# A change to a kernel

A Trainium2 kernel in raw Bass. Each change is traced through the code before it is run; then its result is given, and at the end why.

## The inputs

From the reference program:

~~~python
D_MODEL = 1024
BATCH = 1
SEQ = 512
DEPTH = 2
N_MIXERS = 2
EXPAND = 2
D_INNER = EXPAND * D_MODEL
EPS = 1e-6
GLA_HEADS = 4
GLA_KEY_DIM = D_MODEL // 2
GLA_DK = GLA_KEY_DIM // GLA_HEADS
GLA_DV = D_INNER // GLA_HEADS
GLA_GATE_RANK = 16
GLA_GATE_TAU = 16.0
GLA_CHUNK = 64
GLA_IN = 2 * GLA_KEY_DIM + 2 * D_INNER + GLA_GATE_RANK
S5_GROUP = 16
S5_GROUPS = D_INNER // S5_GROUP
S5_STATE = 64
S5_DT_MIN = 1e-3
S5_DT_MAX = 1e-1
S5_IN = 2 * D_INNER
N_GLA = (DEPTH + 1) // 2
N_S5 = DEPTH // 2
DEPTH_2 = 1
N_META = 16
ROPE_THETA = 10000.0
BLOCK_Q = 128
MLA_HEADS = 8
MLA_Q_RANK = 256
MLA_KV_RANK = 128
MLA_NOPE_DIM = 64
MLA_ROPE_DIM = 32
MLA_QK_DIM = MLA_NOPE_DIM + MLA_ROPE_DIM
MLA_V_DIM = 64
DSA_HEADS = 8
DSA_HEAD_DIM = 64
IDX_HEADS = 8
IDX_DIM = 64
TOPK_MAX = 256
MIX_WIDTH = MLA_HEADS * MLA_V_DIM + DSA_HEADS * DSA_HEAD_DIM
C_IN = sum(IN_SIZES)
D_FF_RAW = -(-8 * D_MODEL // 3)
D_FF = -(-D_FF_RAW // 256) * 256
_drawn_inputs = setup_inputs
def setup_inputs(seed=0):
    out = dict(first_inputs(seed))
    for name, value in second_inputs(seed + 1).items():
        if name != "x":
            out[name + "_2"] = value
    return out
def setup_inputs(seed=0):
    import zlib
    import numpy as np
    out = dict(_drawn_inputs(seed))
    spreads = {}
    factors = {'gla_norm': 3.199,
     'gla_head_gain': 5.782,
     's5_norm': 8.0,
     's5_lam_re': 8.0,
     's5_log_dt': 2.708,
     's5_b_re': 3.427,
     's5_b_im': 3.424,
     's5_c_re': 3.442,
     's5_c_im': 3.415,
     's5_b_glu': 8.0,
     'final_norm': 3.691,
     'attn_norm_g_2': 3.568,
     'mla_q_norm_g_2': 8.0,
     'mla_kv_norm_g_2': 8.0,
     'ffn_norm_g_2': 3.735,
     'final_norm_g_2': 2.783}
    for name, (base, spread) in spreads.items():
        noise = np.random.default_rng([zlib.crc32(name.encode()), seed]).standard_normal(out[name].shape)
        drawn = base * np.exp(spread * noise) if base else spread * noise
        out[name] = __import__('jax').numpy.asarray(drawn.astype(out[name].dtype))
    for name, factor in factors.items():
        out[name] = (out[name] * factor).astype(out[name].dtype)
    return out
~~~

## The kernel

This version passes the check below. Parts that the changes do not touch are left out, as marked.

~~~python
import math
from contextlib import ExitStack
import numpy as np
import concourse.bass as bass
from concourse import mybir
F32 = mybir.dt.float32
I32 = mybir.dt.int32
U32 = mybir.dt.uint32
F32R = mybir.dt.float32r
ALU = mybir.AluOpType
ACT = mybir.ActivationFunctionType
AX_X = mybir.AxisListType.X
P = 128
# ... lines 14 to 21 left out
NPAIR = T // P
# ... lines 23 to 37 left out
NM = 16
T2 = T + NM
HALF = T2 // 2
TPAD = 640
WIDE_UNITS = 5 * 4
ACC_AT = (0, 144, 416, 816, 1344)
MH, MQR, MKR, MNOPE, MROPE, MV = 8, 256, 128, 64, 32, 64
MQK = MNOPE + MROPE
DH, DHD = 8, 64
TOPK = 128
# ... lines 48 to 58 left out
R_C, R_S, R_MC, R_MS, R_P, R_MP, C_CB, R_N = 0, 528, 1056, 1584, 2112, 2240, 2368, 2896
# ... lines 60 to 96 left out
        self.t, self.loads, self.slot = t, loads, t % 2
class Plan:
    def __init__(self):
        self.loads, self.tiles, self.last_use, self.value = [], {}, [], []
# ... lines 101 to 117 left out
def build(nc, a, out):
# ... lines 119 to 180 left out
    plan.tile("kk", ld)
# ... lines 182 to 196 left out
        plan.tile("ukn", ld)
    for _ in range(3):
        plan.tile("ukvv", ld)
# ... lines 200 to 205 left out
    tiles = plan.tiles
# ... lines 207 to 227 left out
    with ExitStack() as ctx:
# ... lines 229 to 342 left out
        PB, o = place("PB", [P, 6, TPAD], lo)
# ... lines 344 to 349 left out
        Km, o = place("Km", [P, MH, T2], u2_lo)
# ... lines 351 to 355 left out
        Vm, o = place("Vm", [P, 5, MH * MV], o)
# ... lines 357 to 363 left out
        mx, o = place("mx", [P, 6, 4], o)
        KR, o = place("KR", [P, T2], o)
# ... lines 366 to 380 left out
        CKh, o = place("CKh", [P, TPAD], o, F32R)
        CKl, o = place("CKl", [P, TPAD], o, F32R)
# ... lines 383 to 385 left out
        PT2 = [place("PT20", [P, 2, TPAD], o)[0], place("PT21", [P, 2, TPAD], pvr_off)[0]]
# ... lines 387 to 396 left out
        PS = ctx.enter_context(nc.psum_tensor("PS", [P, 4, 512], F32))
        PA = ctx.enter_context(nc.psum_tensor("PA", [P, 4, 512], F32))
# ... lines 399 to 401 left out
        tile_done = sem("tile_done")
        slot_free = [sem("slot_free0"), sem("slot_free1")]
# ... lines 404 to 440 left out
        def read_out(eng, tile):
            eng.wait_ge(slot_free[tile.slot], tile.t // 2 + 1)
        mt_in, mt_ps, mt_sb, rt_in, pad_zero = sem("mt_in"), sem("mt_ps"), sem("mt_sb"), sem("rt_in"), sem("pad_zero")
        ro_ps, ro_read, roped, kr_copied, pb_zero = sem("ro_ps"), sem("ro_read"), sem("roped"), sem("kr_copied"), sem("pb_zero")
        wi_ps, wi_ready, idx_ps, relu_ready, acc_used = (
            sem("wi_ps"), sem("wi_ready"), sem("idx_ps"), sem("relu_ready"), sem("acc_used"))
        score_ps, reduced, exp_ready, rsum_ready, p_ready = (
            sem("score_ps"), sem("reduced"), sem("exp_ready"), sem("rsum_ready"), sem("p_ready"))
        pT_ps, pT_sb, pv_out_ps, oa_ready = sem("pT_ps"), sem("pT_sb"), sem("pv_out_ps"), sem("oa_ready")
# ... lines 450 to 455 left out
        def keys(i):
            return NM + (i + 1) * P
        def scores(m, head):
            n = keys(PAIRS[m][1])
            if n <= 512:
                return PA[:, 2 * head + m % 2:2 * head + m % 2 + 1, 0:n]
            return PA[:, 2 * head:2 * head + 2, 0:n // 2]
        def split(ap, i):
            n = keys(i)
            return ap.rearrange("p (h n) -> p h n", h=1 if n <= 512 else 2)
        ROTATIONS = [(QI[:, j, :], 0, P, NM, R_C, tiles["qi"][j]) for j in range(4)]
# ... lines 467 to 474 stand in the diff
                 for c0, w in ([(0, keys(i))] if keys(i) <= 400 else [(0, keys(i) // 2), (keys(i) // 2, keys(i) // 2)])
                 for hp in range(4)]
        assert len(INDEX) == WIDE_UNITS
        PAIRS = []
        for i in range(NPAIR):
# ... lines 480 to 485 stand in the diff
        xt_dram = nc.dram_tensor("xt_rest", (D, T), F32, kind="Internal").ap()
        u_dram = nc.dram_tensor("u_by_block", (DI, T), F32, kind="Internal").ap()
        TWO_PI = 6.283185
        def by_block(ap):
            return ap.rearrange("p (n s) -> p s n", s=TB)
        def sn(ap):
            return ap.rearrange("p (s n) -> p s n", s=TB)
        def slot_view(n, shape, at=0, of=None):
            size = int(np.prod(shape))
            v = (ring if of is None else of)[:, n % NSLOT, at:at + size]
            return v.rearrange("p (k m) -> p k m", k=shape[0]) if len(shape) == 2 else v
        def parts_view(n, shape, at=0):
            return slot_view(n, shape, at, ring_hi), slot_view(n, shape, at, ring_lo)
        def both(pair, *index):
            return tuple(x[index] for x in pair)
# ... lines 501 to 543 left out
        def pe_program(pe):
            def weights_in(n):
                low_parts(pe, n)
            def open_tile(tile):
                weights_in(tile.loads[0])
                if tile.t >= 2:
                    pe.wait_ge(slot_free[tile.slot], tile.t // 2)
            def product(dst, w, x, start, stop):
                pe.matmul(dst, w[0], x[0], start=start, stop=False)
                pe.matmul(dst, w[0], x[1], start=False, stop=False)
                return pe.matmul(dst, w[1], x[0], start=False, stop=stop)
            def feature_tile(tile, weights, rhs, nk, width=T, rows=P, split=None, beside=None):
                open_tile(tile)
                for k in range(nk):
                    if split:
                        pe.wait_ge(xlo_ready, SPLITS[split][0] + k + 1)
                    w, x = weights(k), rhs(k)
                    if width == T:
                        m = product(PS[0:rows, 2 * tile.slot, 0:T], w, x, k == 0, k == nk - 1)
                    else:
                        for h in range(2):
                            m = product(PS[0:rows, 2 * tile.slot + h, 0:HALF], w, tuple(y[:, h * HALF:(h + 1) * HALF] for y in x),
                                        k == 0, k == nk - 1)
                    if k == nk - 1:
                        m.then_inc(tile_done, 1)
                    if beside:
                        beside(k)
            def pair_stage(stage, rhs, width=T, split=None, then=None, beside=None, between=None):
                first = tiles[stage][:2] if split else []
                for tile in first:
                    open_tile(tile)
                for k in range(KD if split else 0):
                    pe.wait_ge(xlo_ready, SPLITS[split][0] + k + 1)
                    for i, tile in enumerate(first):
                        w = parts_view(tile.loads[0], (KD, 2 * P))
                        m = product(PS[:, 2 * tile.slot, 0:T], both(w, slice(None), k, slice(i * P, (i + 1) * P)), rhs(k),
                                    k == 0, k == KD - 1)
                        if k == KD - 1:
                            m.then_inc(tile_done, 1)
                    if between:
                        between(k)
                for i, tile in enumerate(tiles[stage]):
                    if i >= len(first):
                        w = parts_view(tile.loads[0], (KD, 2 * P))
                        feature_tile(tile, lambda k: both(w, slice(None), k, slice((i % 2) * P, (i % 2 + 1) * P)), rhs, KD, width,
# ... lines 589 to 592 left out
            def single_stage(stage, rhs, split=None):
                for i, tile in enumerate(tiles[stage]):
                    w = parts_view(tile.loads[0], (KI, P))
                    feature_tile(tile, lambda k: both(w, slice(None), k), rhs, KI, split=split if i == 0 else None)
# ... lines 597 to 599 left out
            def token_stage(stage, x, ntiles, then=None):
                for i, tile in enumerate(tiles[stage]):
                    first = 2 * (i % ((ntiles + 1) // 2))
                    count = min(2, ntiles - first)
                    for j in range(2):
# ... lines 605 to 612 left out
                        else:
                            m.then_inc(tile_done, 1)
# ... lines 615 to 656 left out
            for i, tile in enumerate(first):
                for k in range(KD):
                    m = pe.matmul(PS[:, 2 * tile.slot, 0:T], wl[:, k, i * P:(i + 1) * P], HTh[:, k, :], start=False, stop=k == KD - 1)
                m.then_inc(tile_done, 1)
# ... lines 661 to 703 left out
            for tt in range(NPAIR):
                for h in range(GH):
# ... lines 706 to 712 left out
                    for e in range(4):
                        dst = PA[:, 2 + no % 2, e * P:(e + 1) * P]
# ... lines 715 to 740 left out
            def dense(stage, m, k0, k1):
# ... lines 742 to 755 left out
                if k1 == KD:
                    ins.then_inc(tile_done, 1)
# ... lines 758 to 873 left out
            def fin_rows():
                pe.wait_ge(rstd_ready, NORMS["attn"][1] + 1)
                for of, to in ((2, PA[:, 0:2, :]), (0, PA[:, 2:4, :])):
                    to = to.rearrange("p a b -> p (a b)")
                    for j, w in token_tiles(T2):
                        m = pe.matmul(to[:, j * P:j * P + w], st[0:w, of, j:j + 1].broadcast_to([w, P]),
# ... lines 880 to 882 left out
            def queries(k):
                return both(U2, slice(None), k, slice(NM, T2))
            def keyed(k):
                return both(U2, slice(None), k, slice(0, T2))
            def rotate(n):
                x, lo_row, hi_row, t0, c, tile = ROTATIONS[n]
                read_out(pe, tile)
# ... lines 890 to 893 left out
                width = T2 - t0
                rows = MQK if hi_row == MQK else P
# ... lines 896 to 901 left out
            def index_scores(n):
                i, hp, c0, w = INDEX[n]
                if n == 0:
                    pe.wait_ge(roped, FIRST_QS)
# ... lines 906 to 922 left out
            def ck_rows():
                pe.wait_ge(rstd_ready, NORMS["ck"][1] + 1)
                pe.wait_ge(ro_read, FIRST_QS)
                for name in ("cq", "ckv"):
                    at, width, place_ = CK_PARTS[name]
                    for j, w in token_tiles(width):
                        m = pe.matmul(place_()[:, j * P:j * P + w], rsc[0:w, at + j:at + j + 1].broadcast_to([w, P]),
# ... lines 930 to 938 left out
            w = parts_view(tiles["kk"][0].loads[0], (KD, KRW))
            feature_tile(tiles["kk"][0], lambda k: both(w, slice(None), k, slice(0, KKW)), keyed, KD, T2, KKW)
            rotate(2)
            feature_tile(tiles["ckv"][0], lambda k: both(w, slice(None), k, slice(KKW, KRW)), keyed, KD, T2)
            rotate(3)
            def head_weights(i):
                if i == 0:
                    rotate(4)
                    read_out(pe, tiles["ckv"][0])
                    read_out(pe, tiles["kk"][0])
                    for t in range(NPAIR):
                        m = pe.matmul(PS[:, 3, 384 + 8 * t:384 + 8 * t + 8], KR[MQK:MQK + 8, NM + t * P:NM + (t + 1) * P],
                                      con[MQK:MQK + 8, C_ID + MQK:C_ID + MQK + 8], start=True, stop=True)
# ... lines 952 to 971 left out
            pe.wait_ge(pad_zero, 2)
            def tokens(k, b):
                return U2hf[:, k * T2 + b * P:k * T2 + (b + 1) * P], U2lf[:, k * T2 + b * P:k * T2 + (b + 1) * P]
            token_stage("vs", tokens, 5, then=lambda i, j: rotate(FIRST_QS + 4 + 2 * i + j) if 2 * i + j < 5 else None)
            norm_applied(pe, "ck")
            w = parts_view(tiles["uqr"][0].loads[0], (2, MH * MQK))
            for i, tile in enumerate(tiles["uqr"]):
                feature_tile(tile, lambda k: both(w, slice(None), k, slice(MH * MNOPE + i * P, MH * MNOPE + (i + 1) * P)),
                             lambda k: both((CQh, CQl), slice(None), k), 2)
            for i, tile in enumerate(tiles["uqn"]):
                feature_tile(tile, lambda k: both(w, slice(None), k, slice(i * P, (i + 1) * P)),
# ... lines 983 to 1007 stand in the diff
                    before = p - 1 if keys(i) <= 512 else p
                    if before > 0:
                        pe.wait_ge(reduced, 2 * before)
                n = keys(i)
                for b in range(scores(p, 0).shape[1]):
                    w = n // scores(p, 0).shape[1]
                    ks = slice(b * w, (b + 1) * w)
                    qs = slice(i * P, (i + 1) * P)
                    for h in range(2):
                        r = slice(h * 64, h * 64 + 64)
                        dst = scores(p, h)[:, b, :]
                        if kind == "mla":
                            m = pe.matmul(dst, Qm[0:MQK, 2 * hp + h, qs], Km[0:MQK, 2 * hp + h, ks], start=True, stop=True)
# ... lines 1021 to 1036 stand in the diff
                kind, i, hp = PAIRS[p]
                pe.wait_ge(pT_sb, p + 1)
                if p >= 2:
                    pe.wait_ge(oa_ready, p - 1)
                vals = Vm if kind == "mla" else VS
                for j in range(i + 2):
                    for h in range(2):
# ... lines 1044 to 1050 stand in the diff
                    transposed(p - 2)
                if p >= 3:
                    with_values(p - 3)
            pair_stage("attn_out", lambda k: both((OAh, OAl), slice(None), k), split="oa")
            for i, tile in enumerate(tiles["ffn_up"]):
                open_tile(tile)
                w = parts_view(tile.loads[0], (2 * KD, P))
                for k, b in [(k, b) for k in range(KD) for b in range(2)] if i == 0 else [(k, b) for b in range(2) for k in range(KD)]:
                    if i == b == 0:
                        pe.wait_ge(xlo_ready, SPLITS["ffn"][0] + k + 1)
                    m = product(PS[:, 2 * tile.slot + b, :], both(w, slice(None), b * KD + k), both((U3h, U3l), slice(None), k),
# ... lines 1062 to 1064 left out
                m.then_inc(tile_done, 1)
# ... lines 1066 to 1074 left out
            for i, tile in enumerate(tiles["ffn_down"]):
                for j in range(2):
                    open_tile(tile) if j == 0 else weights_in(tile.loads[1])
                    w = parts_view(tile.loads[j], (11, P))
                    for k in range(11 * j, 11 * j + 11):
                        if i == 0:
                            pe.wait_ge(xlo_ready, SPLITS["h"][0] + k + 1)
                        m = product(PS[:, 2 * tile.slot, :], both(w, slice(None), k - 11 * j), (hfh(k), HFl[:, k, :]),
# ... lines 1083 to 1087 left out
                m.then_inc(tile_done, 1)
# ... lines 1089 to 1093 left out
        def act_program(act):
# ... lines 1095 to 1119 left out
            def output_squares(stage, name, src):
                for i, tile in enumerate(tiles[stage]):
                    split_weights(tile.loads[-1] + 1)
                    if i > 0:
                        read_out(act, tiles[stage][i - 1])
                        square(name, i - 1, src(i - 1), T)
                    act.wait_ge(tile_done, tile.t + 1)
                read_out(act, tiles[stage][-1])
# ... lines 1128 to 1130 left out
            def split_weights(upto):
                while done[0] <= min(upto, len(plan.loads) - 1):
                    n = done[0]
                    done[0] += 1
                    act.wait_ge(landed[n % NSLOT], plan.value[n])
                    act.activation(ring_hi[:, n % NSLOT, 0:plan.size[n]], ring[:, n % NSLOT, 0:plan.size[n]], ACT.Copy)\
                        .then_inc(whi_ready, 1)
            def high(name, i, src, dst):
                if name in VALS:
                    act.wait_ge(val_ready, VALS[name] + i + 1)
                act.activation(dst, src, ACT.Copy).then_inc(xhi_ready, 1)
            def high_normed(name, dst, width=T):
                for i in range(SPLITS[name][1]):
                    high(name, i, sq[:, i % 2, 0:width], dst(i))
            def evac(tile, dst, func=ACT.Copy, rows=P, **kw):
                split_weights(tile.loads[-1] + 1)
                act.wait_ge(tile_done, tile.t + 1)
                return act.activation(dst, PS[0:rows, 2 * tile.slot, 0:T], func, **kw).then_inc(slot_free[tile.slot], 1)
# ... lines 1149 to 1166 left out
            act.activation(pv[:], PA[:, 3, 3 * P:3 * P + PV_N], ACT.Copy).then_inc(pv_sb, 1)
            act.wait_ge(pv_sb, 1)
            def input_tile(k):
                act.wait_ge(xT_ps, k + 1)
                act.activation(XT[:, k, :], x_bank(k), ACT.Copy).then_inc(xT_odd, 1)
            def input_high(k):
                act.wait_ge(*((xT_odd, (k + 1) // 2) if k % 2 else (xT_even, k // 2 + 1)))
                act.activation(HTh[:, k, :], XT[:, k, :], ACT.Copy, scale=pv[:, PV_GLA + k:PV_GLA + k + 1]).then_inc(xhi_ready, 1)
# ... lines 1175 to 1204 left out
            def value(i):
                tile = tiles["gla_v"][i]
                split_weights(tile.loads[-1] + 1)
                act.wait_ge(tile_done, tile.t + 1)
# ... lines 1209 to 1211 left out
                m.then_inc(slot_free[tile.slot], 1)
# ... lines 1213 to 1256 left out
            def output_high(i):
                act.wait_ge(val_ready, VALS["o"] + i + 1)
                act.activation(by_pair(Oh[:, i, :]), O[:, :, i, :], ACT.Copy).then_inc(xhi_ready, 1)
# ... lines 1260 to 1267 left out
            for i in range(2):
                act.activation(PT[:, 4 * i:4 * i + 4, :].rearrange("p a b -> p (a b)"), PS[:, 1 + 2 * i, :], ACT.Copy).then_inc(pt_sb, 1)
# ... lines 1270 to 1273 left out
            for i, tile in enumerate(tiles["gla_out"]):
# ... lines 1275 to 1278 left out
                act.wait_ge(tile_done, tile.t + 1)
# ... lines 1280 to 1293 left out
            def part_tile(m):
                tile = tiles["glu_a"][m]
                n = KI + m
                act.wait_ge(tile_done, tile.t + 1)
                act.wait_ge(z_out[n % 2], 16 * (n // 2))
                act.activation(SZ5[n % 2], PS[:, 2 * tile.slot, :], ACT.Copy).then_inc(slot_free[tile.slot], 1)
# ... lines 1300 to 1305 left out
            def columns(b):
# ... lines 1307 to 1309 left out
                act.activation(CZ[:, b % 2, :], PS[:, 3, 0:2 * P], ACT.Copy).then_inc(cz_sb, 1)
# ... lines 1311 to 1320 left out
            def b_rows(b, h):
# ... lines 1322 to 1324 left out
                act.activation(WB[:, 4 * h:4 * h + 4, :], PS[:, 1, :].rearrange("p (g m) -> p g m", g=4), ACT.Copy).then_inc(wb_sb, 1)
# ... lines 1326 to 1340 left out
            def outputs_of(b):
# ... lines 1342 to 1344 left out
                act.activation(YB.rearrange("p (s g i) -> p s g i", s=TB, g=4), PA[:, 0, :].rearrange("p (g s i) -> p s g i", g=4, s=TB),
                               ACT.Copy).then_inc(y_sb, 1)
# ... lines 1347 to 1361 left out
            for b in range(NBATCH):
# ... lines 1363 to 1376 left out
                if b == GA + 1:
                    act.wait_ge(gelu_done, GA)
                    act.wait_ge(tile_done, tiles["s5_z"][-1].t + 1)
# ... lines 1380 to 1393 left out
            def last_out(m):
                split_weights(tiles["glu_a"][m].loads[0] + 1)
# ... lines 1396 to 1407 left out
            for i, tile in enumerate(tiles["s5_glu"]):
                split_weights(tile.loads[-1] + 1)
                read_out(act, tile)
# ... lines 1411 to 1417 left out
            def fin_parts(i):
                read_out(act, tiles["s5_out"][i])
                act.activation(U2h[:, i, NM:T2], XT[:, i, :], ACT.Copy, scale=g12[:, i:i + 1]).then_inc(xhi_ready, 1)
# ... lines 1421 to 1429 left out
            for i, tile in enumerate(tiles["s5_out"]):
                split_weights(tile.loads[-1] + 1)
                if i > 0:
                    fin_parts(i - 1)
                if i == 4:
                    act.wait_ge(mt_ps, 1)
                    act.activation(Mm[:], PA[:, 2, 0:KD * NM].rearrange("p (k m) -> p k m", k=KD), ACT.Copy).then_inc(mt_sb, 1)
                if i == 6:
                    act.wait_ge(mg_ready, 1)
                    act.activation(U2h[:, :, 0:NM], Mg[:], ACT.Copy).then_inc(mh_ready, 1)
                act.wait_ge(tile_done, tile.t + 1)
# ... lines 1441 to 1450 left out
            def wide(tile, dst, rows=slice(0, P)):
                split_weights(tile.loads[-1] + 1)
                act.wait_ge(tile_done, tile.t + 1)
                act.activation(dst.rearrange("p (h n) -> p h n", h=2), PS[rows, 2 * tile.slot:2 * tile.slot + 2, 0:HALF], ACT.Copy)\
                    .then_inc(slot_free[tile.slot], 1)
            for i, tile in enumerate(tiles["qi"]):
                evac(tile, QI[:, i, :])
            tile = tiles["kk"][0]
            split_weights(tile.loads[-1] + 1)
            act.wait_ge(tile_done, tile.t + 1)
            for h in range(2):
                m = act.activation(KI_[h * 64:h * 64 + 64, :].rearrange("p (h n) -> p h n", h=2),
                                   PS[0:64, 2 * tile.slot:2 * tile.slot + 2, 0:HALF], ACT.Copy)
            m.then_inc(ki_copied, 1)
            split_weights(tiles["cq"][0].loads[-1] + 1)
# ... lines 1466 to 1476 left out
            act.activation(WI[:], PS[:, 3, 384:384 + 8 * NPAIR].rearrange("p (i h) -> p i h", i=NPAIR), ACT.Copy, scale=8 ** -0.5)\
# ... lines 1478 to 1480 left out
            for tile in (*tiles["ckv"], *tiles["cq"]):
                read_out(act, tile)
# ... lines 1483 to 1495 left out
            for i, tile in enumerate(tiles["qs"]):
# ... lines 1497 to 1499 left out
                if i == 1:
                    high_normed("cq", lambda i: CQh[:, i, :])
                    high("ckv", 0, ssq[:, 0:T2], CKh[:, 0:T2])
            for i, tile in enumerate(tiles["ks"]):
                wide(tile, KS[:, i, :])
            for i, tile in enumerate(tiles["vs"]):
                split_weights(tile.loads[-1] + 1)
                act.wait_ge(tile_done, tile.t + 1)
# ... lines 1508 to 1552 stand in the diff
            split_weights(tiles["attn_out"][0].loads[0] + NSLOT - 1)
            def ffn_parts(i):
                read_out(act, tiles["attn_out"][i])
                act.activation(U3h[:, i, :], XT[:, i, :], ACT.Copy, scale=pv[:, PV_FFN + i:PV_FFN + i + 1]).then_inc(xhi_ready, 1)
                square("ffn", i, XT[:, i, :], T)
            for i, tile in enumerate(tiles["attn_out"]):
                split_weights(tile.loads[-1] + 1)
                if i > 0:
                    ffn_parts(i - 1)
                act.wait_ge(tile_done, tile.t + 1)
            ffn_parts(KD - 1)
            split_weights(tiles["ffn_up"][0].loads[-1] + 1)
            std("ffn", T, D)
            for i, tile in enumerate(tiles["ffn_up"]):
                split_weights(tile.loads[-1] + 1)
# ... lines 1568 to 1574 left out
            for i, tile in enumerate(tiles["ffn_down"]):
                split_weights(tile.loads[-1] + 1)
                if i > 0:
                    read_out(act, tiles["ffn_down"][i - 1])
                    square("fin2", i - 1, XT[:, i - 1, :], T)
                if i == 5:
                    act.wait_ge(ot_ps, 4)
                    for tt in range(NPAIR):
                        act.activation(OT[:, tt, 0:T], PA[:, tt, :], ACT.Copy).then_inc(ot_copied, 1)
                act.wait_ge(tile_done, tile.t + 1)
            link(act.activation(warm[:], con[:, C_EPS:C_EPS + 1], ACT.Sqrt))
            read_out(act, tiles["ffn_down"][-1])
# ... lines 1587 to 1591 left out
            for tt in range(NPAIR):
                act.activation(OT[:, tt, 0:T], OT[:, tt, 0:T], ACT.Copy, scale=rsc[:, tt:tt + 1]).then_inc(ot_first, 1)
        def dve_program(dve):
# ... lines 1595 to 1618 left out
            def norm(name, src, dst, gain, width, then=None):
                scales(name, width)
                for i in range(NORMS[name][2]):
                    dve.scalar_tensor_tensor(out=dst(i), in0=src(i), scalar=pv[:, gain + i:gain + i + 1], in1=scale_rows(width),
# ... lines 1623 to 1625 left out
            def norm_split(name, src, hi, lo_, gain, width, r=None):
                r = scale_rows(width) if r is None else r
# ... lines 1628 to 1636 left out
            tt, ts, stt = dve.tensor_tensor, dve.tensor_scalar, dve.scalar_tensor_tensor
# ... lines 1638 to 1671 left out
            dve.wait_ge(tile_done, tile.t + 1)
            tt(R16[:], PS[:, 2 * tile.slot, 0:T], rs1[:], ALU.mult).then_inc(slot_free[tile.slot], 1)
# ... lines 1674 to 1799 left out
            def gate(i):
                tile = tiles["gla_z"][i]
                dve.wait_ge(tile_done, tile.t + 1)
                tt(SZ[:, i % 2, :], PS[:, 2 * tile.slot, :], rs1[:], ALU.mult).then_inc(slot_free[tile.slot], 1)
# ... lines 1804 to 1845 left out
            for i, tile in enumerate(tiles["gla_out"]):
# ... lines 1847 to 1855 left out
                dve.wait_ge(tile_done, tile.t + 1)
                dve.tensor_tensor(XT[:, i, :], XT[:, i, :], PS[:, 2 * tile.slot, :], ALU.add).then_inc(slot_free[tile.slot], 1)
# ... lines 1858 to 1920 left out
            def scaled(stage, m):
                tile = tiles[stage][m]
                dve.wait_ge(tile_done, tile.t + 1)
                if stage == "s5_z" and m >= 2:
                    dve.wait_ge(z_out[m % 2], 16 * (m // 2))
                tt(U[:, m, :] if stage == "s5_u" else SZ5[m % 2], PS[:, 2 * tile.slot, :], rs5[:], ALU.mult)\
                    .then_inc(slot_free[tile.slot], 1)
# ... lines 1928 to 1970 left out
            for i, tile in enumerate(tiles["s5_glu"]):
# ... lines 1972 to 1982 left out
                dve.wait_ge(tile_done, tile.t + 1)
# ... lines 1984 to 1986 left out
                tt(sq[:, i % 2, 0:T], PS[:, 2 * tile.slot, :], SZ5[i % 2], ALU.add).then_inc(slot_free[tile.slot], 1)
# ... lines 1988 to 1995 left out
            dve.memset(U2hf[:, KD * T2:U2W].bitcast(F32), 0.0).then_inc(pad_zero, 1)
            dve.memset(U2lf[:, KD * T2:U2W].bitcast(F32), 0.0).then_inc(pad_zero, 1)
# ... lines 1998 to 2015 left out
            for i, tile in enumerate(tiles["s5_out"]):
                dve.wait_ge(tile_done, tile.t + 1)
                tt(by_block(XT[:, i, :]), by_block(XT[:, i, :]), sn(PS[:, 2 * tile.slot, :]), ALU.add).then_inc(slot_free[tile.slot], 1)
# ... lines 2019 to 2021 left out
                if i == 5:
                    dve.wait_ge(mt_sb, 1)
                    tt(Mg[:], Mm[:], pv[:, PV_ATT:PV_ATT + KD].unsqueeze(2).broadcast_to([P, KD, NM]), ALU.mult).then_inc(mg_ready, 1)
# ... lines 2025 to 2034 left out
            dve.memset(CKh[:, T2:TPAD].bitcast(F32), 0.0).then_inc(pad_zero, 1)
            dve.memset(CKl[:, T2:TPAD].bitcast(F32), 0.0).then_inc(pad_zero, 1)
# ... lines 2037 to 2056 left out
            def scaled_out(tile, dst, rows=slice(0, P)):
                dve.wait_ge(tile_done, tile.t + 1)
                tt(halves(dst, 2), PS[rows, 2 * tile.slot:2 * tile.slot + 2, 0:HALF], halves(cs[rows, :], 2), ALU.mult)\
                    .then_inc(slot_free[tile.slot], 1)
            def latent_queries(i):
                tile = tiles["cq"][i]
                dve.wait_ge(tile_done, tile.t + 1)
                tt(CQ[:, i, :], PS[:, 2 * tile.slot, 0:T], cs[:, NM:T2], ALU.mult).then_inc(slot_free[tile.slot], 1)
            def rotate(n):
                x, lo_row, hi_row, t0, c, tile = ROTATIONS[n]
                width = T2 - t0
# ... lines 2068 to 2070 left out
                tt(halves(ro[r, n % 2, 0:width], 2), PA[r, 2 * (n % 2):2 * (n % 2) + 2, 0:width // 2],
                   halves(rt[r, sin + t0:sin + T2], 2), ALU.mult).then_inc(ro_read, 1)
                link(tt(x[r, :], x[r, :], rt[r, c + t0:c + T2], ALU.mult))
                dve.wait_ge(ro_read, n + 1)
                if n < FIRST_QR:
                    tt(x[r, :], x[r, :], ro[r, n % 2, 0:width], ALU.add).then_inc(roped, 1)
                else:
                    for j in range(4):
                        q = slice(j * MROPE, (j + 1) * MROPE)
                        ins = tt(Qm[MNOPE:MQK, 4 * (n - FIRST_QR) + j, :], x[q, :], ro[q, n % 2, 0:width], ALU.add)
                    ins.then_inc(roped, 1)
# ... lines 2082 to 2084 left out
            link(dve.memset(KR[0:64, :], 0.0))
            scaled_out(tiles["kk"][0], KR[64:KKW, :], slice(64, KKW))
# ... lines 2087 to 2093 left out
            def causal(i):
                return rt[:, C_CB + T2 - keys(i):C_CB + T2]
            def summed_up(n):
# ... lines 2097 to 2099 left out
                for h in range(2):
                    of, weight = RL[:, n % 2, h, 0:w], WI[:, i, 2 * hp + h:2 * hp + h + 1]
                    if hp == h == 0:
                        link(ts(here, of, weight, None, ALU.mult))
                    else:
                        ins = stt(out=here, in0=of, scalar=weight, in1=here, op0=ALU.mult, op1=ALU.add)
# ... lines 2106 to 2109 left out
                if hp == 3 and c0 + w == keys(i):
                    link(tt(acc_of(i), acc_of(i), causal(i), ALU.subtract))
            chosen = [0]
            def select(rounds):
                for _ in range(rounds):
                    i, last = chosen[0] // (TOPK // 8), chosen[0] % (TOPK // 8) == TOPK // 8 - 1
# ... lines 2116 to 2118 left out
                    if last:
                        link(ts(acc_of(i), acc_of(i), TAKEN, 1.0, ALU.is_equal, ALU.subtract))
# ... lines 2121 to 2138 left out
            stt(out=ssq[:, 0:T2], in0=CK[:], scalar=pv[:, PV_GKV:PV_GKV + 1], in1=CK_PARTS["ckv"][2](),
                op0=ALU.mult, op1=ALU.mult).then_inc(val_ready, 1)
            for k in range(2):
                low("cq", k, sq[:, k, 0:T], CQh[:, k, :], CQl[:, k, :])
            low("ckv", 0, ssq[:, 0:T2], CKh[:, 0:T2], CKl[:, 0:T2])
            for n in range(12, len(INDEX)):
                summed_up(n)
                select(1)
# ... lines 2147 to 2156 stand in the diff
                dve.tensor_copy(OA[:, (0 if kind == "mla" else 4) + hp, i * P:(i + 1) * P], PS[:, 2 + p % 2, 2 * P:3 * P])\
                    .then_inc(oa_ready, 1)
            def inverse_sums(p):
                for n in (2 * p, 2 * p + 1):
                    dve.wait_ge(exp_ready, n + 1)
                    dve.reciprocal(mx[:, n % 6, 2:3], mx[:, n % 6, 1:2]).then_inc(rsum_ready, 1)
            dve.wait_ge(pb_zero, 1)
            for p, (kind, i, hp) in enumerate(PAIRS):
                if p >= 4:
                    output(p - 4)
                nk = keys(i)
                bias = causal(i) if kind == "mla" else acc_of(i)
                dve.wait_ge(score_ps, p + 1)
                if p >= 3:
                    dve.wait_ge(pT_ps, p - 2)
                for h in range(2):
# ... lines 2173 to 2179 stand in the diff
                    k = p - XT_PAIR
# ... lines 2181 to 2187 stand in the diff
                dve.wait_ge(xhi_ready, SPLITS["ffn"][0] + i + 1)
                stt(out=U3l[:, i, :], in0=XT[:, i, :], scalar=pv[:, PV_FFN + i:PV_FFN + i + 1], in1=U3h[:, i, :].bitcast(F32),
                    op0=ALU.mult, op1=ALU.subtract).then_inc(xlo_ready, 1)
            for i in range(KD):
                low("oa", i, OA[:, i, :], OAh[:, i, :], OAl[:, i, :])
            norm_applied(dve, "fin")
            for i, tile in enumerate(tiles["attn_out"]):
                dve.wait_ge(tile_done, tile.t + 1)
                tt(XT[:, i, :], XT[:, i, :], PS[:, 2 * tile.slot, :], ALU.add).then_inc(slot_free[tile.slot], 1)
# ... lines 2197 to 2204 left out
            for i, tile in enumerate(tiles["ffn_up"]):
                dve.wait_ge(tile_done, tile.t + 1)
                tt(SF[:, i % 2, :], PS[:, 2 * tile.slot, :], rs1[:], ALU.mult).then_inc(gate_ready, 1)
                tt(HF[:, i, :], PS[:, 2 * tile.slot + 1, :], rs1[:], ALU.mult).then_inc(slot_free[tile.slot], 1)
# ... lines 2209 to 2211 left out
                read_out(dve, tile)
                tt(HF[:, i, :], HF[:, i, :], SF[:, i % 2, :], ALU.mult).then_inc(h_ready, 1)
            low("h", KF - 1, HF[:, KF - 1, :], hfh(KF - 1), HFl[:, KF - 1, :])
            for i, tile in enumerate(tiles["ffn_down"]):
                sum_squares("fin2", i - 1)
                dve.wait_ge(tile_done, tile.t + 1)
                tt(XT[:, i, :], XT[:, i, :], PS[:, 2 * tile.slot, :], ALU.add).then_inc(slot_free[tile.slot], 1)
                read_out(dve, tile)
                ts(FO[:, i, :], XT[:, i, :], pv[:, PV_FIN2 + i:PV_FIN2 + i + 1], None, ALU.mult).then_inc(fo_ready, 1)
# ... lines 2221 to 2224 left out
            for j in range(NPAIR):
                ts(OT[:, j, T:D], PA[:, j, :], rsc[:, j:j + 1], None, ALU.mult).then_inc(ot_second, 1)
        def pool_program(pool):
# ... lines 2228 to 2233 left out
            def split_weights(upto):
                while done[0] <= min(upto, len(plan.loads) - 1):
                    n = done[0]
                    done[0] += 1
                    if n in DVE_LOADS:
                        continue
                    at = slice(0, plan.size[n])
                    pool.wait_ge(whi_ready, n + 1)
                    pool.tensor_tensor(ring_lo[:, n % NSLOT, at], ring[:, n % NSLOT, at], ring_hi[:, n % NSLOT, at].bitcast(F32),
                                       ALU.subtract).then_inc(wlo_ready, 1)
                    low_parts(pool, n)
            split_weights(S5_LOAD)
            pool.wait_ge(pw_ready, 1)
            pool.wait_ge(tile_done, tiles["gla_out"][-1].t + 1)
            def factor(i, b):
                return PW[:, i, :, b * BG:(b + 1) * BG].rearrange("p k g -> p g k").unsqueeze(3).broadcast_to([P, BG, TB, SGRP])
            def rows(ap):
                return ap.rearrange("p (g j) -> p g j", g=BG).unsqueeze(2).broadcast_to([P, BG, TB, SGRP])
# ... lines 2252 to 2271 left out
                link(pool.tensor_tensor(four(W1[b % 3][:]), factor(0, b), rows(CZ[:, p, 0:P]), ALU.mult))
                link(pool.tensor_tensor(four(w_tmp[:]), factor(1, b), rows(CZ[:, p, P:2 * P]), ALU.mult))
                pool.tensor_tensor(W1[b % 3][:], W1[b % 3][:], w_tmp[:], ALU.add).then_inc(w_ready, 1)
                pool.wait_ge(w_ready, b + 1)
            split_weights(tiles["s5_out"][0].loads[0])
            pool.wait_ge(xlo_ready, sum(SPLITS["z"]))
            pool.dma_start(MT[0:NM, :], a["meta_tokens_2"]).then_inc(mt_in, 16)
            pool.dma_start(rt[:], a["rotary_constants"]).then_inc(rt_in, 16)
# ... lines 2280 to 2287 stand in the diff
            pool.wait_ge(p_ready, 2 * MH * NPAIR)
            split_weights(len(plan.loads) - 1)
        def sp_program(sp):
            def factor_loads(b):
                gs = slice(b * BG, (b + 1) * BG)
                if b == 0:
                    sp.wait_ge(tile_done, tiles["gla_z"][-1].t + 1)
                if b >= 2:
# ... lines 2296 to 2319 left out
            for n, parts in enumerate(plan.loads):
                if n >= NSLOT:
                    if n - NSLOT in HALVES:
                        sp.wait_ge(half_used, HALVES.index(n - NSLOT) + 1)
                    else:
                        sp.wait_ge(tile_done, plan.last_use[n - NSLOT] + 1)
                for src, at, shape, *cols in parts:
                    dst = slot_view(n, shape, at)
                    sp.dma_start(dst[:, :, cols[0]] if cols else dst, src).then_inc(landed[n % NSLOT], 16)
# ... lines 2329 to 2331 left out
                if n == S5_LOAD + 2:
                    for tile in tiles["gla_out"][-2:]:
                        read_out(sp, tile)
# ... lines 2335 to 2391 left out
~~~

## The check

Each version is built for the chip and then run in the instruction-level simulator with its race detector on. The run must end, and the outputs must be finite and agree with the reference within bounds. A version can fail by a data race, a semaphore race, a deadlock, NaN or inf, wrong values, a read of memory that it has not written, or a refusal by the build. The simulator fills memory that was never written with NaN and refuses most reads of bytes that still belong to an earlier tile. The race detector takes semaphore waits and drains, with what follows from them, as order. Queue order serves between TensorE's matmuls and transposes, except in the row-tile case below; on another engine it does not order a compute instruction's write after an earlier compute instruction's read, whatever the distance. It also counts as data races, when nothing orders them, two engines on one PSUM bank and 32-partition quadrant, reads included; two matmuls from different row tiles of one tiling mode into one bank and quadrant; and two Pool instructions in which different Q7 cores both read or both write the same 16 partitions, the cores being counted from each operand's start partition. A wait on an engine's compute instruction covers its earlier compute instructions. Most reads of SBUF or PSUM bytes last written under another tensor's name are refused, padding included.

## Change 1, to the kernel above

~~~diff
--- before.py
+++ after.py
@@ -467,8 +467,9 @@
         ROTATIONS += [(KI_[:], 0, P, 0, R_C, tiles["kk"][0])]
         FIRST_QS = len(ROTATIONS)
         ROTATIONS += [(QS[:, j, :], 0, P, NM, R_C, tiles["qs"][j]) for j in range(4)]
+        ROTATIONS += [(KR[:], MNOPE, MQK, 0, R_MC, tiles["kk"][0])]
+        KEYS_TURNED = len(ROTATIONS)
         ROTATIONS += [(KS[:, j, :], 0, P, 0, R_C, tiles["ks"][j]) for j in range(4)]
-        ROTATIONS += [(KR[:], MNOPE, MQK, 0, R_MC, tiles["kk"][0])]
         FIRST_QR = len(ROTATIONS)
         ROTATIONS += [(QR[:, j, :], 0, P, NM, R_MC, tiles["uqr"][j]) for j in range(2)]
         INDEX = [(i, hp, c0, w) for i in range(NPAIR)
@@ -480,6 +481,9 @@
             for kind in ("dsa", "mla") if i == 0 else ("mla", "dsa"):
                 PAIRS += [(kind, i, hp) for hp in range(4)]
         FIRST_MLA = PAIRS.index(("mla", 0, 0))
+        def turned_banks(p):
+            return PA if p == len(PAIRS) - 1 else PS
+        OUT_SPLIT, FIRST_CHOICE = len(PAIRS) - 8, 3
         XT_PAIR = len(PAIRS) - KD - 1
         z_dram = nc.dram_tensor("z_gates", (DI, T), F32, kind="Internal").ap()
         g_dram = nc.dram_tensor("glu_parts", (DI, T), F32, kind="Internal").ap()
@@ -983,25 +987,11 @@
                              lambda k: both((CQh, CQl), slice(None), k), 2)
                 if i < 2:
                     rotate(FIRST_QR + i)
-            w = parts_view(tiles["ukn"][0].loads[0], (MH * P,))
-            pe.wait_ge(pad_zero, 4)
-            for i, tile in enumerate(tiles["ukn"]):
-                feature_tile(tile, lambda k: both(w, slice(None), slice(i * P, (i + 1) * P)),
-                             lambda k: (CKh[:, 0:T2], CKl[:, 0:T2]), 1, T2)
-            for i, tile in enumerate(tiles["ukvv"]):
-                open_tile(tile)
-                for b in range(2 if i < 2 else 1):
-                    t0 = (2 * i + b) * P
-                    m = product(PS[:, 2 * tile.slot + b, :], (CKh[:, t0:t0 + P], CKl[:, t0:t0 + P]),
-                                both(w, slice(None), slice(MH * MNOPE, MH * P)), True, True)
-                m.then_inc(tile_done, 1)
             def scored(p):
                 kind, i, hp = PAIRS[p]
                 if p == 0:
                     pe.wait_ge(ro_read, len(ROTATIONS))
                     pe.wait_ge(roped, len(ROTATIONS))
-                    for tile in tiles["ukvv"][-2:]:
-                        read_out(pe, tile)
                 if p == FIRST_MLA:
                     pe.wait_ge(kr_copied, 1)
                 if p > 0:
@@ -1021,16 +1011,36 @@
                         else:
                             m = pe.matmul(dst, QS[r, hp, qs], KS[r, hp, ks], start=True, stop=True)
                 m.then_inc(score_ps, 1)
+            EARLY = 2
+            w = parts_view(tiles["ukn"][0].loads[0], (MH * P,))
+            pe.wait_ge(pad_zero, 4)
+            for i, tile in enumerate(tiles["ukn"]):
+                feature_tile(tile, lambda k: both(w, slice(None), slice(i * P, (i + 1) * P)),
+                             lambda k: (CKh[:, 0:T2], CKl[:, 0:T2]), 1, T2)
+            for i, tile in enumerate(tiles["ukvv"]):
+                open_tile(tile)
+                for b in range(2 if i < 2 else 1):
+                    t0 = (2 * i + b) * P
+                    m = product(PS[:, 2 * tile.slot + b, :], (CKh[:, t0:t0 + P], CKl[:, t0:t0 + P]),
+                                both(w, slice(None), slice(MH * MNOPE, MH * P)), True, True)
+                m.then_inc(tile_done, 1)
+                if i < EARLY:
+                    scored(i)
             def transposed(p):
                 i = PAIRS[p][1]
-                if p > 0:
-                    pe.wait_ge(pT_sb, p)
-                if i + 2 > 4 and p >= 2:
-                    pe.wait_ge(oa_ready, p - 1)
+                if p == 0:
+                    for tile in tiles["ukvv"][-2:]:
+                        read_out(pe, tile)
+                to = turned_banks(p)
+                if to is PS:
+                    if p > 0:
+                        pe.wait_ge(pT_sb, p)
+                    if i + 2 > 4 and p >= 2:
+                        pe.wait_ge(oa_ready, p - 1)
                 for h in range(2):
                     pe.wait_ge(p_ready, 2 * p + h + 1)
                     for j in range(i + 2):
-                        dst = PS[:, h, j * P:(j + 1) * P] if j < 4 else PS[:, 2 + p % 2, h * P:(h + 1) * P]
+                        dst = to[:, h, j * P:(j + 1) * P] if j < 4 else to[:, 2 + p % 2, h * P:(h + 1) * P]
                         ins = pe.transpose(dst, PB[:, (2 * p + h) % 6, j * P:(j + 1) * P], ident)
                 ins.then_inc(pT_ps, 1)
             def with_values(p):
@@ -1044,7 +1054,7 @@
                         ins = pe.matmul(PS[h * 64:h * 64 + 64, 2 + p % 2, 2 * P:3 * P], vals[:, j, (2 * hp + h) * 64:(2 * hp + h + 1) * 64],
                                         PT2[p % 2][:, h, j * P:(j + 1) * P], start=j == 0, stop=j == i + 1)
                 ins.then_inc(pv_out_ps, 1)
-            for p in range(len(PAIRS) + 3):
+            for p in range(EARLY, len(PAIRS) + 3):
                 if p < len(PAIRS):
                     scored(p)
                 if 2 <= p < len(PAIRS) + 2:
@@ -1508,45 +1518,58 @@
                 for b in range(2 if i < 2 else 1):
                     m = act.activation(VS[:, 2 * i + b, :], PS[:, 2 * tile.slot + b, :], ACT.Copy, scale=st[:, 2, 2 * i + b:2 * i + b + 1])
                 m.then_inc(slot_free[tile.slot], 1)
+            def rotary_keys(j):
+                ins = act.activation(Km[MNOPE:MQK, 2 * j:2 * j + 2, :],
+                                     KR[MNOPE:MQK, :].unsqueeze(1).broadcast_to([MROPE, 2, T2]), ACT.Copy)
+                if j == 3:
+                    ins.then_inc(kr_copied, 1)
             for i, tile in enumerate(tiles["uqr"]):
                 evac(tile, QR[:, i, :], scale=-MQK ** -0.5)
+            act.wait_ge(roped, KEYS_TURNED)
+            rotary_keys(0)
             for i, tile in enumerate(tiles["uqn"]):
                 act.wait_ge(tile_done, tile.t + 1)
                 act.activation(Qm[0:MNOPE, 2 * i, :], PS[0:64, 2 * tile.slot, 0:T], ACT.Copy, scale=-MQK ** -0.5)
                 act.activation(Qm[0:MNOPE, 2 * i + 1, :], PS[64:P, 2 * tile.slot, 0:T], ACT.Copy, scale=-MQK ** -0.5)\
                     .then_inc(slot_free[tile.slot], 1)
+                if i < 3:
+                    rotary_keys(i + 1)
             for i, tile in enumerate(tiles["ukn"]):
                 act.wait_ge(tile_done, tile.t + 1)
                 for h in range(2):
                     ins = act.activation(Km[0:MNOPE, 2 * i + h, :].rearrange("p (h n) -> p h n", h=2),
                                          PS[h * 64:h * 64 + 64, 2 * tile.slot:2 * tile.slot + 2, 0:HALF], ACT.Copy)
                 ins.then_inc(slot_free[tile.slot], 1)
-            for i, tile in enumerate(tiles["ukvv"]):
-                act.wait_ge(tile_done, tile.t + 1)
-                nb = 2 if i < 2 else 1
-                act.activation(Vm[:, 2 * i:2 * i + nb, :], PS[:, 2 * tile.slot:2 * tile.slot + nb, :], ACT.Copy).then_inc(slot_free[tile.slot], 1)
-            split_weights(tiles["attn_out"][0].loads[0])
             def exponentials(p):
                 nk = keys(PAIRS[p][1])
                 for n in (2 * p, 2 * p + 1):
                     act.wait_ge(reduced, n + 1)
                     act.activation(PB[:, n % 6, 0:nk], PB[:, n % 6, 0:nk], ACT.Exp, scale=-1.0, bias=mx[:, n % 6, 0:1],
                                    accum_out=mx[:, n % 6, 1:2]).then_inc(exp_ready, 1)
+            for i, tile in enumerate(tiles["ukvv"]):
+                if i == 1:
+                    exponentials(0)
+                act.wait_ge(tile_done, tile.t + 1)
+                nb = 2 if i < 2 else 1
+                act.activation(Vm[:, 2 * i:2 * i + nb, :], PS[:, 2 * tile.slot:2 * tile.slot + nb, :], ACT.Copy).then_inc(slot_free[tile.slot], 1)
             def copy_transposed(p):
                 i = PAIRS[p][1]
+                of = turned_banks(p)
                 act.wait_ge(pT_ps, p + 1)
                 if p >= 2:
                     act.wait_ge(pv_out_ps, p - 1)
                 n = min(i + 2, 4) * P
-                ins = act.activation(PT2[p % 2][:, :, 0:n], PS[:, 0:2, 0:n], ACT.Copy)
+                ins = act.activation(PT2[p % 2][:, :, 0:n], of[:, 0:2, 0:n], ACT.Copy)
                 if i + 2 > 4:
-                    ins = act.activation(PT2[p % 2][:, :, n:n + P], PS[:, 2 + p % 2, 0:2 * P].rearrange("p (h n) -> p h n", h=2), ACT.Copy)
+                    ins = act.activation(PT2[p % 2][:, :, n:n + P], of[:, 2 + p % 2, 0:2 * P].rearrange("p (h n) -> p h n", h=2), ACT.Copy)
                 ins.then_inc(pT_sb, 1)
             for p in range(len(PAIRS) + 2):
-                if p < len(PAIRS):
+                if 0 < p < len(PAIRS):
                     exponentials(p)
                 if p >= 2:
                     copy_transposed(p - 2)
+                if p == OUT_SPLIT:
+                    split_weights(tiles["attn_out"][0].loads[0])
             for i in range(KD):
                 act.wait_ge(oa_ready, len(PAIRS) - (KD - 1 - i) if i >= 4 else PAIRS.index(("mla", NPAIR - 1, i)) + 1)
                 high("oa", i, OA[:, i, :], OAh[:, i, :])
@@ -2147,10 +2170,6 @@
             for n, rounds in zip(range(FIRST_QS, len(ROTATIONS)), (5, 5, 4, 4, 4, 4, 3, 2, 1, 0, 0)):
                 rotate(n)
                 select(rounds)
-                if n == FIRST_QR - 1:
-                    dve.wait_ge(roped, FIRST_QR)
-                    dve.wait_ge(tile_done, tiles["vs"][-1].t + 1)
-                    dve.tensor_copy(Km[MNOPE:MQK, :, :], KR[MNOPE:MQK, :].unsqueeze(1).broadcast_to([MROPE, MH, T2])).then_inc(kr_copied, 1)
             def output(p):
                 kind, i, hp = PAIRS[p]
                 dve.wait_ge(pv_out_ps, p + 1)
@@ -2173,7 +2192,7 @@
                     n = 2 * p + h
                     dve.tensor_tensor_reduce(split(PB[:, n % 6, 0:nk], i), scores(p, h), split(bias, i), 1.0, -TAKEN, ALU.add, ALU.min,
                                              mx[:, n % 6, 0:1]).then_inc(reduced, 1)
-                if 0 < p <= 3 * TOPK // 16:
+                if 0 <= p - FIRST_CHOICE < 3 * TOPK // 16:
                     select(1)
                 inverse_sums(p)
                 if 0 <= p - XT_PAIR < KD:
@@ -2181,7 +2200,13 @@
                     stt(out=XT[:, k, :], in0=XT[:, k, :], scalar=pv[:, PV_FIN + k:PV_FIN + k + 1], in1=rs1[:], op0=ALU.mult, op1=ALU.mult)\
                         .then_inc(normed, 1)
             assert chosen[0] == NPAIR * (TOPK // 8)
-            for p in range(len(PAIRS) - 4, len(PAIRS)):
+            output(len(PAIRS) - 4)
+            for n in (2 * len(PAIRS) - 2, 2 * len(PAIRS) - 1):
+                dve.wait_ge(p_ready, n)
+                dve.wait_ge(rsum_ready, n + 1)
+                nk = keys(PAIRS[n // 2][1])
+                ts(PB[:, n % 6, 0:nk], PB[:, n % 6, 0:nk], mx[:, n % 6, 2:3], None, ALU.mult).then_inc(p_ready, 1)
+            for p in range(len(PAIRS) - 3, len(PAIRS)):
                 output(p)
             def ffn_low(i):
                 read_out(dve, tiles["attn_out"][i])
@@ -2280,8 +2305,8 @@
             split_weights(tiles["vs"][0].loads[-1])
             pool.wait_ge(acc_used, len(INDEX))
             pool.memset(PB[:], 0.0).then_inc(pb_zero, 1)
-            split_weights(tiles["attn_out"][0].loads[0])
-            for n in range(2 * MH * NPAIR):
+            split_weights(tiles["ukvv"][0].loads[0])
+            for n in range(2 * MH * NPAIR - 2):
                 nk = keys(PAIRS[n // 2][1])
                 pool.wait_ge(rsum_ready, n + 1)
                 pool.tensor_scalar(PB[:, n % 6, 0:nk], PB[:, n % 6, 0:nk], mx[:, n % 6, 2:3], None, ALU.mult).then_inc(p_ready, 1)
~~~

### Trace

1. Hunks in order.
 - ROTATIONS: the KR entry moves from index 13 to 9, and KS entries move to 10..13. KEYS_TURNED is 10; FIRST_QR stays 14.
 - New `turned_banks`, `OUT_SPLIT` = 24 and `FIRST_CHOICE` = 3.
 - PE: `scored(0)` and `scored(1)` go inside the ukvv loop; the `read_out` of `ukvv[-2:]` moves to `transposed(0)`; the last pair's transposes go to PA.
 - PE main loop starts at 2.
 - ACT: four `rotary_keys` copies of KR into Km, `exponentials(0)` inside the ukvv loop, `copy_transposed` from PA for the last pair, and the attn_out split at p == 24.
 - DVE: the KR copy is removed, the choice rounds shift by two pairs, and scaling of n = 62 and 63 is added.
 - Pool: splits only through the ukvv load, and scales 62 entries.

2. Rotation order. KR at n = 9 and formerly n = 13 has the same parity, so it uses PA banks 2,3 and `ro` slot 1 as before. PE issues n = 9..13 in the vs stage, then 14 and 15 beside uqn. DVE runs 5..15 in order, with 11 entries in `rounds`. KS tiles precede vs, and every tuple carries its own tile. The counts agree. Lines 890-901 and 2068-2070 are left out.

3. Does ACT read KR after its rotation? Each DVE rotation increments `roped` once, so n = 9 takes it to 10, and `act.wait_ge(roped, KEYS_TURNED)` waits for 10. PE issues rotate(9) in the vs stage, earlier than uqr, so nothing in that chain depends on ACT's later work. The wait is exact.

4. Km lies at `u2_lo`, and the removed block waited for the last vs tile before writing. Can ACT now overwrite U2's high parts while PE reads them? Before `rotary_keys(0)`, ACT's `evac` of both uqr tiles waits for `tile_done` of tiles issued after vs. TensorE matmuls complete in program order, as the Trainium skill's TensorE page says, so the vs reads are finished. The missing wait is replaced. The operand is [32, 2, 528] from partition 64, with a zero-step source dim; ACT can read and write SBUF.

5. `kr_copied`: j = 0 precedes uqn, and j = 1, 2, 3 follow uqn tiles 0, 1, 2 (four tiles for eight heads). One increment occurs, at j = 3, and it covers the earlier copies. FIRST_MLA = 4, where PE waits for 1. Km rows 0..63 come from ukn evacuation; PE passes the ukvv `read_out` in `transposed(0)` at trip 2, before pair 4, and that covers ACT's earlier ukn copies. Vm is covered likewise before `with_values(0)` at trip 3.

6. Early scores. `scored(0)` waits for `ro_read` 16 and `roped` 16, so all PA reads by rotations are done. i = 0 has 144 keys: pair 0 uses PA banks 0 and 2, pair 1 banks 1 and 3. Pair 1 has `before` = 0, with disjoint banks. Pair 2 reuses banks 0 and 2 after `reduced` 2. The ukvv products are in PS, so DVE's PA reads do not meet them. The local `w` inside `scored` does not change the outer weight view.

7. Can the ukvv loop deadlock? ACT evacuates ukvv[0], then waits for `reduced` 1 and 2. DVE needs `score_ps` 1, issued by PE right after ukvv[0], and `pb_zero`. Pool does the memset before splitting the ukvv load, without needing PE's pair work. DVE then waits for `exp_ready` 2, which ACT supplies. PE's ukvv[1] opens on a slot freed by ukn, and ukvv[2] on the slot of ukvv[0], released before `exponentials(0)`. The ring turns.

8. PS reuse. `transposed(0)` writes PS banks 0 and 1. It first waits for both last ukvv tiles, one per slot, so all four banks are free. This is the removed wait in its new place, ahead of the first PS write that needs it.

9. Weight splits. The ukvv products use the ukn load. Does ACT still make its high part? `evac` of uqr calls `split_weights(loads[-1] + 1)`, reaching the next load, if the load order is uqr/uqn then ukn. Pool splits it under `split_weights(tiles["ukvv"][0].loads[0])`. The attn_out load is split by ACT at p = 24 and by Pool after `p_ready` 64; PE needs it only after the pair loop. Loads assigned to `DVE_LOADS` are left out.

10. Choice rounds. Before the pairs, n = 12..19 give 8 and the tuple gives 32: 40 of 64. The 24 rest now run at p = 3..26. Row block 2 needs 8 more, done at p = 10, first used by dsa at p = 20. Row block 3 needs 16, done at p = 26, first used at p = 28. The assertion holds and no mask is used unfinished.

11. `p_ready`: Pool gives 1..62. DVE waits for 62, increments to 63, waits for 63, increments to 64. The increments are ordered, so PE's waits for 63 and 64 each have one source order. DVE has waited for `exp_ready` 64 in `inverse_sums(31)` and for `rsum_ready` 63 and 64. PB slots 2 and 3 are written only by this chain; Pool does not touch n = 62 or 63.

12. Tail liveness. `output(28)` needs `with_values(28)`, at PE trip 31, which needs `pT_sb` 29 and `oa_ready` 27. Trip 32's `transposed(30)` needs `oa_ready` 29, that is `output(28)`, placed before the DVE scaling. Pool's entries 60 and 61 need only `rsum_ready`. Trip 33's `transposed(31)` then gets 63 and 64 while `output(29)` comes later; since this transpose skips `oa_ready`, there is no cycle. Had it kept `oa_ready` 30, DVE still scales before `output(29)`.

13. Is PA free for `transposed(31)`? Pair 31 has 528 keys, so its scores fill all four banks at 264 columns. `p_ready` 63 is a DVE instruction after both reductions, so the reads are complete. Transposes write banks 0 and 1 to column 511 and bank 3 columns 0..255; ACT reads exactly `of[:, 0:2, 0:512]` and bank 3 columns 0..255. The dsa scores from row tile 64 in banks 2,3 are ordered ahead by that same wait.

14. Skipped waits for pair 31: the `pT_sb` wait protected PS banks 0 and 1, which it does not write, and `oa_ready` protected PS bank 3. `with_values(30)` and `with_values(31)` keep `pT_sb` 31 and 32 plus `oa_ready` 29 and 30. PT2[1] is rewritten after `pv_out_ps` 30, when pair 29 has used it. Visible later stages reach PE only through OA, hence after `pT_sb` 32.

15. Weighing: no fault was found. The riskiest new access is the last pair's transpose into PA over live scores, closed by `pe.wait_ge(p_ready, 2 * p + h + 1)` met by DVE's own scaling. Next is ACT's write of Km over U2's high part, closed by the uqr `tile_done` waits. The omitted lines leave some doubt, but the forecast is a pass.

Verdict before the run: it passes the check (chance of passing: 85 in 100).

### Result

The version passed the check. It also gave the right result on a Trainium2 chip.

## Why change 1 passed

A near version deadlocked:

~~~text
DeadlockException: Deadlock detected!
simulate(): machine quiescent with 31 timeline(s) still parked — deadlock:
  core 0 I-10608: parked on SemWait { wait: SyncWait { sync_type: semaphore, id: 103, ant_name: Some("tile_done"), wait_mode: sem_ge_imm, wait_value: Some(133), wait_reg: None }, receive_overhead_ns: 8 }
  core 0 I-13467: parked on SemWait { wait: SyncWait { sync_type: semaphore, id: 220, ant_name: Some("ro_ps"), wait_mode: sem_ge_imm, wait_value: Some(15), wait_reg: None }, receive_overhead_ns: 7 }
[cut]
~~~

From that version to this one:

~~~diff
--- before.py
+++ after.py
@@ -2306,4 +2306,5 @@
             pool.wait_ge(acc_used, len(INDEX))
             pool.memset(PB[:], 0.0).then_inc(pb_zero, 1)
+            split_weights(tiles["ukvv"][0].loads[0])
             for n in range(2 * MH * NPAIR - 2):
                 nk = keys(PAIRS[n // 2][1])
~~~

The easiest break was Pool's place in a ring. Before its scaling loop Pool splits only through `tiles["vs"][0].loads[-1]`, unless `split_weights(tiles["ukvv"][0].loads[0])` stands there; that is the near version's only difference. `product` uses the low part `w[1]`, and `open_tile` waits through `low_parts`. Without the line Pool parks at `pool.wait_ge(rsum_ready, n + 1)` with n = 0, and no low part is made for the `uqr` weights.

PE then likely stops at the first `uqr` tile, so `rotate(FIRST_QR + i)` with i = 0, which is rotation 14, is never issued. The message shows this: `ro_ps` waited at 15 is DVE's rotation 14. `tile_done` at 133 is likely ACT's `evac` of that `uqr` tile. DVE does not reach pair 0, so `inverse_sums` never raises `rsum_ready` and Pool never moves.

With the line, Pool makes the low parts through the load shared by `ukn` and `ukvv` before its first pair wait; `attn_out` can wait until after the loop. The rule, from the code, is that an in-order engine must finish what its consumers need before it waits on their results. The tail also holds: 62 scalings on Pool and two on DVE make 64.

The trace in hindsight. The forecast was right. Step 7 traced the ring DVE, ACT and Pool around pair 0, and step 9 named the deciding line, "Pool splits it under `split_weights(tiles["ukvv"][0].loads[0])`". Neither followed what its absence does: the halt comes earlier, at the `uqr` tiles and rotation 14, and not in the pair loop. Step 15 ranked the PA transpose and the Km write as riskiest, while the near run broke at the split. Step 9 rested on an assumed load order ("if the load order is uqr/uqn then ukn") and on the unseen `DVE_LOADS`; step 2 left the rotation lines open. The simulator pass settles these doubts for the checker.

To carry over. When weight splits are moved around a loop in which the same engine waits on results of its consumers, check that every load needed before the first such result is split ahead of the loop, and that only loads that none of the awaited results needs are left for after it.
